# A change to a kernel

A Trainium2 kernel in raw Bass. Each change is traced through the code before it is run; then its result is given, and at the end why.

## The inputs

From the reference program:

~~~python
D_MODEL = 1024
BATCH = 1
SEQ = 256
DEPTH = 2
DEC_BATCH = 8
DEC_SEQ = 8
PAST_LEN = 2048
PAGE_SIZE = 128
BRANCH_W = D_MODEL
N_BRANCH = 3
D_FF = ((8 * D_MODEL // 3 + 127) // 128) * 128
CHUNK = 128
EPS = 1e-6
RET_HEADS = 8
RET_DK = BRANCH_W // RET_HEADS
RET_DV = BRANCH_W // RET_HEADS
RET_GN_EPS = 1e-5
ROPE_BASE = 10000.0
SSM_HEADDIM = 64
SSM_HEADS = BRANCH_W // SSM_HEADDIM
SSM_GROUPS = 2
SSM_STATE = 128
CONV_W = 4
CONV_DIM = BRANCH_W + 2 * SSM_GROUPS * SSM_STATE
RWKV_HEADDIM = 64
RWKV_HEADS = BRANCH_W // RWKV_HEADDIM
LORA_W = 64
LORA_A = 64
LORA_G = 128
RWKV_PROJ = 3 * BRANCH_W + LORA_W + LORA_A + LORA_G
RWKV_GN_EPS = 64e-5
N_MEM = 256
X_HEADS = 4
X_HEAD_DIM = D_MODEL // X_HEADS
RET_PROJ = 4 * BRANCH_W
SSM_PROJ = BRANCH_W + CONV_DIM + SSM_HEADS
GATE_PROJ = N_BRANCH * D_MODEL
PROJ = RET_PROJ + SSM_PROJ + RWKV_PROJ + GATE_PROJ
PROJ_SPLITS = [RET_PROJ, RET_PROJ + SSM_PROJ, RET_PROJ + SSM_PROJ + RWKV_PROJ]
~~~

The reference program's inputs, by name, type and shape:

~~~text
x_prompt: float32 [1, 256, 1024]
x_sample: float32 [8, 8, 1024]
mem_prompt: float32 [1, 256, 1024]
state_ret: float32 [2, 8, 8, 128, 128]
state_ssm: float32 [2, 8, 16, 64, 128]
state_conv: float32 [2, 8, 3, 1536]
state_rwkv: float32 [2, 8, 16, 64, 64]
state_shift: float32 [2, 8, 1, 3328]
cache_mem_k: float32 [2, 8, 256, 4, 256]
cache_mem_v: float32 [2, 8, 256, 4, 256]
ffa_norm: float32 [2, 1024]
ffa_w1: float32 [2, 1024, 2816]
ffa_w3: float32 [2, 1024, 2816]
ffa_w2: float32 [2, 2816, 1024]
mix_norm: float32 [2, 1024]
w_in: float32 [2, 1024, 13072]
ssm_conv_w: float32 [2, 4, 1536]
ssm_conv_b: float32 [2, 1536]
ssm_dt_bias: float32 [2, 16]
ssm_a_log: float32 [2, 16]
ssm_d: float32 [2, 16]
ssm_norm: float32 [2, 1024]
rwkv_mu: float32 [2, 3328]
rwkv_w0: float32 [2, 1024]
rwkv_w_w2: float32 [2, 64, 1024]
rwkv_a0: float32 [2, 1024]
rwkv_w_a2: float32 [2, 64, 1024]
rwkv_w_g2: float32 [2, 128, 1024]
rwkv_k_k: float32 [2, 1024]
rwkv_k_a: float32 [2, 1024]
rwkv_r_k: float32 [2, 16, 64]
rwkv_lnx_g: float32 [2, 1024]
rwkv_lnx_b: float32 [2, 1024]
w_branch: float32 [2, 3, 1024, 1024]
w_out: float32 [2, 1024, 1024]
xattn_norm: float32 [2, 1024]
mem_norm: float32 [2, 1024]
xattn_wq: float32 [2, 1024, 1024]
xattn_wk: float32 [2, 1024, 1024]
xattn_wv: float32 [2, 1024, 1024]
xattn_wo: float32 [2, 1024, 1024]
ffb_norm: float32 [2, 1024]
ffb_w1: float32 [2, 1024, 2816]
ffb_w3: float32 [2, 1024, 2816]
ffb_w2: float32 [2, 2816, 1024]
final_norm: float32 [1024]
~~~

## The kernel

This version passes the check below. Parts that the changes do not touch are left out, as marked.

~~~python
from contextlib import ExitStack, nullcontext
import math
import numpy as np
import concourse.bass as bass
from concourse import mybir
from concourse.alu_op_type import AluOpType as ALU
F32, F32R = mybir.dt.float32, mybir.dt.float32r
ACT = mybir.ActivationFunctionType
AX_X = mybir.AxisListType.X
P = 128
D = 1024
KT = D // P
L = 2
TP = 256
NS, SL = 8, 8
T = TP + NS * SL
DFF = 2816
FT = DFF // P
# ... lines 19 to 23 left out
CB = 12
RT = 26
C64 = 64
# ... lines 27 to 57 left out
FILLS = {"fill_rwkv": 0, "fill_ssd": 20}
# ... lines 59 to 62 left out
TOKQ = [0, 1, 8, 7]
# ... lines 64 to 96 left out
    seqrow = (np.arange(NS)[:, None] == np.arange(64)[None, :] // SL)
    c["seqrow"] = np.tile(seqrow.reshape(1, -1), (P, 1))
# ... lines 99 to 133 left out
class Marks:
    def __init__(self, sem, names):
        self.sem = sem
        self.value = {n: i + 1 for i, n in enumerate(names)}
        self.hits = 0
        assert len(self.value) == len(names)
    def hit(self, name):
        self.hits += 1
        assert self.value[name] == self.hits, (name, self.value[name], self.hits)
        return self.hits
class Engine:
# ... lines 145 to 150 left out
    def mark(self, ins, marks, name):
        value = marks.hit(name)
        ins.then_inc(marks.sem, 1)
        self.eng.wait_ge(marks.sem, value)
# ... lines 155 to 167 left out
IN_PAIRS = [0, 4, 1, 5, 2, 6, 3, 7]
TBS = [(0, 128), (128, 128), (256, 64)]
# ... lines 170 to 173 left out
def rwkv_steps(engine):
    out = []
    for c in range(NCH + 1):
# ... lines 177 to 194 left out
        add("sa", "V")
        add("out", "P")
        add("done", "V")
    if engine == "V":
        out += two_ahead("only", "updated", KT)
    if engine == "P":
# ... lines 201 to 220 stand in the diff
        return ["silu"] + [("tr", tb) for tb in range(3)]
    out = ["qd"] if engine == "V" else []
    out += [("tr", tb) for tb in range(3)]
    steps = [(tb, q) for tb in range(3) for q in range(2)]
    for m in range(6):
        out += [(*steps[m], "score")]
# ... lines 227 to 231 left out
UNITS = [("p", t, hd) for t in range(2) for hd in range(NX)] + [("s", b, 0) for b in SAMPLES]
def att_steps(engine):
    n = len(UNITS)
    first, step = {"P": ([("v", 0), ("v", 1), ("s", 0)], lambda u: [("s", u + 1), ("t", u), ("o", u)]),
# ... lines 236 to 248 left out
def build(nc, ins, outs):
    with ExitStack() as ctx:
        def sem(name):
            return ctx.enter_context(nc.semaphore(name))
# ... lines 253 to 265 left out
        gp = ctx.enter_context(nc.psum_tensor("gemm_banks", [P, RING, 512], F32))
        mp = ctx.enter_context(nc.psum_tensor("mixer_banks", [P, 4, 512], F32))
        def bank(k):
            return mp[:, k, :] if k < 4 else gp[:, k - 4, :]
# ... lines 270 to 283 left out
        def split(v, *dims):
            if len(dims) < 2:
                return v
            names = "abcdef"[:len(dims)]
            return v.rearrange(f"p ({' '.join(names)}) -> p {' '.join(names)}", **dict(zip(names, dims)))
        def K(name, lo=0, hi=P):
            a, n = CONST[name]
            return const[lo:hi, a:a + n]
        def PR(name, i=0, parts=P):
            a, _ = PF[name]
            if isinstance(i, int):
                return par[0:parts, a + i:a + i + 1]
            return par[0:parts, bass.ds(i + a, 1)]
        def rep(v, n):
            return v.unsqueeze(1).to_broadcast([v.shape[0], n, v.shape[1]])
        def head_rows(hh):
            return slice(64 * hh, 64 * hh + 64)
        def each(v, n):
            return v.unsqueeze(len(v.shape)).to_broadcast([*v.shape, n])
# ... lines 303 to 307 left out
        R = Region(0, X0)
# ... lines 309 to 315 left out
        R = Region(0, X0)
        merged = R(KT, T)
        gtmp = R(2, T)
        R = Region(2 * KT * T, X0)
# ... lines 320 to 323 left out
        R = Region(0, 6 * KT * T)
# ... lines 325 to 329 left out
        R = Region(6 * KT * T + KT * NMEM, X0)
# ... lines 331 to 334 left out
        R = Region()
        mixed = R(RT, T)
        S = split(flat(mixed)[:, 24 * T:24 * T + KT * C64], KT, C64)
# ... lines 338 to 365 left out
        R = Region(0, AW - KT * T)
        xc = R(CB, T)
        z = R(KT, T)
        taps = R(CB, CW)
        sst = R(D)
        assert R.at >= 4 * KT * T
        dts = R(10, T)
# ... lines 373 to 379 stand in the diff
        seg, sco = R(2, 4, P), R(2, 4, P)
        ytok = R(D)
        Cm = R(2, NS, C64)
        bm, cbm = R(2, 2, P), R(2, P)
        dg = R(NS + 2, 16)
        sroot, sinv = R(T), R(T)
        assert R.at <= AW - KT * T - CB * (NS + 1) * 3
# ... lines 387 to 392 stand in the diff
        qkvg = R(32, T)
        ktok, vtk = R(3, D), R(3, D)
        pt = R(2, 4 * P)
        Sr = R(NS, KT, P)
        rtab = R(2560)
        rb_back = split(rtab[:, 0:KT * T], KT, T)
# ... lines 399 to 411 left out
        gated, own_act, own_dve = sem("gated"), sem("own_act"), sem("own_dve")
# ... lines 413 to 417 left out
        dma = {n: (sem(n), 16 * c) for n, c in
# ... lines 419 to 426 left out
        final_root, final_inv, final_done = (sem(f"final_{n}") for n in ("root", "inv", "done"))
# ... lines 428 to 443 left out
        rw = {e: marks(f"rwkv_{n}", rwkv_steps(e)) for e, n in (("P", "products"), ("V", "vector"), ("A", "copies"))}
# ... lines 445 to 448 left out
        cv_v = marks("conv_filtered", list(range(CB)))
        cv_a = marks("conv_silu", list(range(CB)))
        ss = {e: marks(f"ssd_{n}", ssd_steps(e)) for e, n in (("P", "products"), ("V", "vector"), ("A", "scalar"))}
        rt = {e: marks(f"ret_{n}", ret_steps(e)) for e, n in (("P", "products"), ("V", "vector"), ("A", "scalar"))}
        gate_open = marks("gate_sigmoids", [1, 2])
        at = {e: marks(f"att_{n}", att_steps(e)) for e, n in (("P", "products"), ("V", "vector"), ("A", "scalar"))}
# ... lines 455 to 457 left out
        def splits(eng, split_chunk, start, count, work, unit=RING, step=1, at_=0):
            def turn(i, c, whole):
                for d in range(step):
                    if d == at_:
                        work(i, c)
                    if whole or start + c + AHEAD + d in RANK:
                        split_chunk(i, unit, start + c + AHEAD + d)
# ... lines 465 to 480 left out
        def _(sp):
# ... lines 482 to 491 left out
            with sp.Fori(0, L) as layer:
                at8 = at2 = 0
                filled = []
                for name, count in SEGS:
# ... lines 496 to 502 left out
                    done = 0
                    if b == 0:
                        for c in range(RING):
                            load(layer, c, src, c, None)
                        done = RING
                    if name in FILLS:
                        filled = [(FILLS[name] + c, b + c) for c in range(count)]
# ... lines 510 to 536 left out
        def _(pool):
# ... lines 538 to 549 left out
            def fill(seg, start, end):
                for c in range(start, end):
                    weights(0, RING, BASE[seg] + c)
            with pool.Fori(0, L) as l:
                n = 0
                pool.dma_start(par[:], ins["par"][l]).then_inc(dma["par_here"][0], 16)
                pool.dma_start(sh_in, ins["shift"][l]).then_inc(dma["shift_here"][0], 16)
# ... lines 557 to 559 left out
                pool.wait_ge(n_full.sem, n_full.value[("mix", PARTS[-1])])
                pool.dma_start(lora_w, ins["lora"][l]).then_inc(dma["lora_here"][0], 16)
                pool.dma_start(outs["x"], x).then_inc(dma["x_stored"][0], 16)
                fill("rwkv", AHEAD, RT // 2)
                arrived(pool, l, "x_stored")
                pool.dma_start(conv_s, ins["conv"][l]).then_inc(dma["conv_here"][0], 16)
                fill("rwkv", RT // 2, RT)
                fill("fill_rwkv", 0, AHEAD)
                pool.wait_ge(pre_v.sem, pre_v.value["mixed"])
                pool.dma_start(outs["shift"][l], sh_out).then_inc(dma["shift_stored"][0], 16)
                fill("fill_rwkv", AHEAD, PREP_FILLS + AHEAD)
                for g in GROUPS:
                    pool.wait_ge(rw["V"].sem, rw["V"].value[(NCH - 1, "done", g)])
                n += save(outs["p_rwkv"][l], S)
                for b in SAMPLES:
                    pool.dma_start(sample_state(b), ins["rwkv"][l, b]).then_inc(dma["rwkv_states_here"][0], 16)
                pool.wait_ge(rw["V"].sem, rw["V"].value[("updated", KT - 1)])
# ... lines 577 to 586 left out
                pool.wait_ge(hn_v.sem, hn_v.value[("rw", "done")])
                pool.dma_start(z, outs["fill"][:, 0:KT]).then_inc(dma["z_back"][0], 16)
                for b in SAMPLES:
                    pool.dma_start(ssS[:, b], ins["ssm"][l, b]).then_inc(dma["ssd_states_here"][0], 16)
                pool.wait_ge(conv_kept, 1)
                n += save(outs["p_conv"][l], conv_p)
                n += save(outs["s_conv"][l], conv_s)
                fill("fill_ssd", AHEAD, 20)
                for c in range(AHEAD):
                    weights(0, RING, BASE["ret"] + c)
# ... lines 597 to 606 stand in the diff
                pool.dma_start(qkvg[:, 16:32], outs["fill"][:, KT:3 * KT]).then_inc(dma["vg_back"][0], 16)
                pool.dma_start(rtab, ins["rettab"]).then_inc(dma["rettab_here"][0], 16)
                for b in SAMPLES:
                    pool.dma_start(Sr[:, b], ins["ret"][l, b]).then_inc(dma["ret_states_here"][0], 16)
                pool.wait_ge(rt["V"].sem, rt["V"].value[(1, 1, "out")])
                n += save(outs["p_ret"][l], Sp)
                for b in SAMPLES:
                    b = b // 2 + 4 * (b % 2)
                    pool.wait_ge(rt["V"].sem, rt["V"].value[("update", b % 4)])
# ... lines 616 to 618 left out
                pool.dma_start(gates[:, 1:3].rearrange("p a b t -> p (a b) t"),
                               outs["fill"][:, 3 * KT:5 * KT]).then_inc(dma["gates_back"][0], 16)
                arrived(pool, l, "stored", n)
                pool.wait_ge(hn_v.sem, hn_v.value[("ret", "done")])
                arrived(pool, l, "ssd_stored")
                arrived(pool, l, "x_stored")
                pool.dma_start(rb_back, outs["ssd"]).then_inc(dma["ssd_back"][0], 16)
                pool.dma_start(x, outs["x"]).then_inc(dma["x_back"][0], 16)
                pool.dma_start(mem, ins["mem"]).then_inc(dma["mem_here"][0], 16)
                def load_kv(b):
                    pool.dma_start(kc[b % 4], ins["kc"][l, b]).then_inc(dma[f"kv_here{b % 4}"][0], 16)
                    pool.dma_start(vc[b % 4], ins["vc"][l, b]).then_inc(dma[f"kv_here{b % 4}"][0], 16)
# ... lines 631 to 637 left out
                pool.wait_ge(low_here.sem, low_here.value[("xattn", PARTS[-1])])
                load_kv(2)
                arrived(pool, l, "stored", n)
                pool.wait_ge(at["P"].sem, at["P"].value[("v", 1)])
                load_kv(3)
                for b in SAMPLES[4:]:
                    pool.wait_ge(at["P"].sem, at["P"].value[("o", 8 + b - 4)])
# ... lines 645 to 652 left out
        def _(pe):
            mm, tr = nc.tensor.matmul, nc.tensor.transpose
# ... lines 655 to 715 left out
            def fill(seg, count):
                for c in range(filled[seg], filled[seg] + count):
                    pos = BASE[seg] + c
                    pe.wait_ge(weights_high, RANK[pos] + 1)
                    if seg == "fill_ssd":
                        pe.wait_ge(psum_free, RING + pos)
                    elif c < 2:
                        pe.wait_ge(psum_free, RING + BASE["rwkv"] + RT - 2)
                    else:
                        pe.wait_ge(psum_free, RING + pos - 1)
                    slot, dst = RANK[pos] % AHEAD, fill_bank(seg, c)
                    for k in range(KT):
                        w = slice(k * P, (k + 1) * P)
                        mm(dst, w_high[:, slot, w], in_high[:, k], start=(k == 0), stop=False)
                        mm(dst, w_high[:, slot, w], in_low[:, k], start=False, stop=False)
                    pe.wait_ge(weights_split, RANK[pos] + 1)
                    for k in range(KT):
                        w = slice(k * P, (k + 1) * P)
                        ins_ = mm(dst, w_low[:, slot, w], in_high[:, k], start=False, stop=(k == KT - 1))
                        if k == 0:
                            ins_.then_inc(high_used, 1)
                    ins_.then_inc(chunk_done, 1)
                filled[seg] += count
# ... lines 739 to 765 left out
            def sums(marks_, name, table, src, n=T, waits=(), at_=0):
                for m, v in waits:
                    pe.wait_ge(m, v)
                for k in range(KT):
                    ins_ = mm(mp[:, at_, 0:n], table, src(k), start=(k == 0), stop=(k == KT - 1))
                ins_.then_inc(marks_.sem, 1)
                marks_.hit(name)
            def norm(tag, sq, n=T):
                sums(n_sum, tag, K("ones"), lambda k: sq[:, k, :], n, [(n_sq.sem, n_sq.value[tag])],
                     1 if tag == "mem" else 0)
            def hit(ins_, m, name):
                ins_.then_inc(m.sem, 1)
                m.hit(name)
            def need(m, name):
                pe.wait_ge(m.sem, m.value[name])
# ... lines 781 to 809 left out
            def rwkv():
# ... lines 811 to 816 left out
                V, A, M = rw["V"], rw["A"], rw["P"]
# ... lines 818 to 823 left out
                for c in range(NCH + 1):
# ... lines 825 to 859 left out
                    if c == NCH:
                        arrived(pe, layer, "rwkv_states_here")
                        for g in GROUPS:
                            def read(p, q):
                                for b in SAMPLES:
                                    for hh in range(2):
                                        r_ = head_rows(hh)
                                        ins_ = mm(split(view(g, 2, 0, 128)[r_, q], 2, C64)[:, :, b * SL:(b + 1) * SL],
                                                  sample_state(b)[r_, p], AR[r_, p, c, :, b * SL:(b + 1) * SL],
                                                  start=True, stop=True)
                                return ins_
# ... lines 871 to 899 left out
                for p in range(KT):
# ... lines 901 to 905 left out
                    hit(mm(st, Btokbd[:, p], SAx[:, p % 2].rearrange("p a b -> p (a b)"), start=False, stop=True),
                        M, ("update", p))
                need(V, ("updated", KT - 1))
                headnorm("rw", Bt, E, "bones")
                fill("fill_rwkv", 4)
# ... lines 911 to 929 stand in the diff
                        tr(bank(2)[0:n, g * P:(g + 1) * P], xc[:, 8 + g, tc], K("ident"))
                    for g in range(2):
# ... lines 932 to 966 stand in the diff
                                rows = slice(32 * (b // 4), 32 * (b // 4) + 32)
                                ins_ = mm(bank(g)[rows, 0:512], Cm[:, g, b, rows], ssS[:, b, g * 512:(g + 1) * 512],
# ... lines 969 to 1006 stand in the diff
                arrived(pe, layer, "vg_back")
                for tb, (c0, n) in enumerate(TBS):
                    if tb:
                        need(V, ("tr", tb - 1))
                        need(A, ("tr", tb - 1))
# ... lines 1012 to 1017 left out
                def score(m):
                    tb, q = steps[m]
                    c0, n = TBS[tb]
                    if m >= 2:
                        need(V, (*steps[m - 2], "score"))
                    for j in range(4):
                        hd = 4 * q + j
# ... lines 1025 to 1027 left out
                def out(m):
# ... lines 1029 to 1033 left out
                    for j in range(4):
                        hd = 4 * q + j
# ... lines 1036 to 1051 left out
                def read(q):
                    for b in (0, 4, 1, 5, 2, 6, 3, 7):
                        qm, h = (qm01, qm23)[b % 4 // 2][:, b % 2], b // 4
                        for j in range(4):
                            ins_ = mm(bank(6 + q)[32 * j:32 * j + 32, h * P:(h + 1) * P], qm[:, 4 * q + j, 32 * h:32 * h + 32],
                                      Sr[:, b, 4 * q + j], start=(b == 0), stop=(b % 4 == 3),
                                      tile_position=(0, 32 * j), skip_group_check=True)
                    hit(ins_, M, ("read", q))
# ... lines 1060 to 1069 left out
                for j in range(4):
                    need(V, ("only", j))
                    need(V, (2, 1, "out") if j < 2 else ("update", j - 2))
                    for hd in range(8):
                        for h in range(2):
                            rows = slice(32 * h, 32 * h + 32)
# ... lines 1076 to 1082 left out
            def attention():
                V, A, M = at["V"], at["A"], at["P"]
                pe.wait_ge(psum_free, evacuated["xq"])
                def run(name, u):
# ... lines 1087 to 1091 left out
                    kind, a, hd = UNITS[u]
# ... lines 1093 to 1140 left out
                for name, u in att_steps("P"):
# ... lines 1142 to 1177 left out
        def _(act_):
            A_ = Engine(act_, own_act)
            f = nc.scalar.activation
            def need(m, name):
                act_.wait_ge(m.sem, m.value[name])
            def rsqrt(root, sums_, inv, m, name):
                A_(f(root, sums_, ACT.Ln, bias=K("eps")[:, 0:1], scale=1.0 / D))
                A_.mark(f(inv, root, ACT.Exp, scale=-0.5), m, name)
# ... lines 1186 to 1240 left out
            def fill(seg, count):
                for c in range(filled[seg], filled[seg] + count):
                    i, pos = FILLS[seg] + c, BASE[seg] + c
                    act_.wait_ge(chunk_done, pos + 1)
                    if i >= STAGES:
                        act_.wait_ge(fill_stored[i % STAGES], 16 * (i // STAGES))
                    f(stage[:, i % STAGES], fill_bank(seg, c), ACT.Copy).then_inc(psum_free, 1)
                    weights(0, RING, pos + AHEAD)
                filled[seg] += count
# ... lines 1250 to 1299 left out
            def rwkv():
# ... lines 1301 to 1303 left out
                V, A, M = rw["V"], rw["A"], rw["P"]
# ... lines 1305 to 1334 left out
            def ssm_columns():
                V, A = ss["V"], ss["A"]
# ... lines 1337 to 1346 left out
                for c in range(1 + CB):
# ... lines 1348 to 1350 left out
                    here = gp[:, (b + c) % RING]
                    if c == 0:
                        f(dts[0:16, 1], here[0:16, 0:T], ACT.Identity, bias=PR("dt_bias", 0, 16)).then_inc(psum_free, 1)
                    else:
                        f(taps[:, c - 1, 3:3 + TP], here[:, 0:TP], ACT.Copy)
                        f(taps_s[:, c - 1, :, 3:], here[:, TP:T].rearrange("p (b t) -> p b t", t=SL),
                          ACT.Copy).then_inc(psum_free, 1)
# ... lines 1358 to 1370 left out
                act_.wait_ge(psum_free, evacuated["ssm"])
                f(conv_p, taps[:, :, TP:TP + 3], ACT.Copy)
                f(conv_s, taps_s[:, :, :, SL:], ACT.Copy).then_inc(conv_kept, 1)
                silus(1 + CB)
                arrived(act_, layer, "z_back")
                A_.mark(f(z, z, ACT.Silu), A, "z")
# ... lines 1377 to 1399 stand in the diff
                act_.wait_ge(psum_free, evacuated["ret"])
                A_.mark(f(qkvg[:, 24:32], qkvg[:, 24:32], ACT.Silu), A, "silu")
                for tb, (c0, n) in enumerate(TBS):
                    need(M, ("tr", tb))
                    A_(f(vtk[0:n, tb, 0:512], bank(6)[0:n, 0:512], ACT.Copy))
                    A_.mark(f(vtk[0:n, tb, 512:1024], bank(7)[0:n, 0:512], ACT.Copy), A, ("tr", tb))
                headnorm("ret", hsq, hroot, K("eps")[:, 1:2])
            def merge_gates():
                b = BASE["gates"]
                flat_gates = gates.rearrange("p a b t -> p (a b) t")
                def sigmoid(i, c):
                    act_.wait_ge(chunk_done, i * RING + (b + c + 1))
                    f(flat_gates[:, i * RING + c, :], gp[:, c % RING, 0:T], ACT.Sigmoid).then_inc(psum_free, 1)
                stream("gates", sigmoid)
            def gate(j):
                A_.mark(f(gates[:, j], gates[:, j], ACT.Sigmoid), gate_open, j)
            def attention():
                V, A, M = at["V"], at["A"], at["P"]
                for name, u in att_steps("A"):
# ... lines 1419 to 1496 left out
        def _(dve):
            V_ = Engine(dve, own_dve)
            tt, ts, stt = nc.vector.tensor_tensor, nc.vector.tensor_scalar, nc.vector.scalar_tensor_tensor
            copy = nc.vector.tensor_copy
            def need(m, name):
                dve.wait_ge(m.sem, m.value[name])
# ... lines 1503 to 1659 left out
            def rwkv():
                V, A, M = rw["V"], rw["A"], rw["P"]
# ... lines 1662 to 1715 left out
                def only(p):
                    if p >= 2:
                        need(M, ("update", p - 2))
                    V_(tt(Vx[:, p % 2], rep(Vc[:, p], NS), each(K("seqcol"), C64), ALU.mult))
                    V_.mark(tt(SAx[:, p % 2], rep(SAc[:, p], NS), each(K("seqcol"), C64), ALU.mult), V, ("only", p))
# ... lines 1721 to 1743 left out
            def ssm_columns():
                V, A = ss["V"], ss["A"]
                D_ = lambda k: dts[0:16, k]
# ... lines 1747 to 1763 left out
                V_(tt(D_(6), D_(6), D_(4), ALU.mult))
                V_(tt(D_(1), D_(6), D_(2), ALU.add))
                V_(ts(D_(2), D_(1), dts[0:16, 9, 0:1], -1.0, ALU.mult, ALU.mult))
                V_(nc.vector.tensor_tensor_scan(D_(0), K("reset128", 0, 16), D_(2), 0.0, ALU.mult, ALU.add))
                cp, lp = (D_(k)[:, 0:TP].rearrange("p (c t) -> p c t", t=P) for k in (0, 7))
# ... lines 1769 to 1774 stand in the diff
                V_(tt(D_(7), D_(7), D_(1), ALU.mult))
                id16 = K("ident", 0, 16)[:, 0:16]
                V_(tt(dg[0:16, 0:2], each(D_(8)[:, P - 1:TP:P], 16), rep(id16, 2), ALU.mult))
                V_.mark(tt(dg[0:16, 2:], each(D_(8)[:, TP + SL - 1:T:SL], 16), rep(id16, NS), ALU.mult), V, "small")
                for i in range(4, CB):
                    convolve(i)
            def ssd():
# ... lines 1782 to 1862 stand in the diff
                V_(tt(qd[:, :, 0:P], qkvg[:, 0:8, P:TP], qtab, ALU.mult))
                for b in SAMPLES:
                    ins_ = tt(qd[:, :, P + b * SL:P + (b + 1) * SL], qkvg[:, 0:8, TP + b * SL:TP + (b + 1) * SL],
                              qtab[:, :, 0:SL], ALU.mult)
                    V_(ins_) if b < NS - 1 else V_.mark(ins_, V, "qd")
# ... lines 1868 to 1875 left out
                def score(m):
# ... lines 1877 to 1884 left out
                def out(m):
                    tb, q = steps[m]
                    c0, n = TBS[tb]
# ... lines 1888 to 1920 left out
                def only(j):
                    if j >= 2:
                        need(M, ("update", j - 2))
                    V_.mark(ts(ktok[0:64, j % 2], ktok[0:64, 2], K("own4", 0, 64)[:, j:j + 1], None, ALU.mult), V, ("only", j))
                only(0)
                only(1)
                for j in range(4):
# ... lines 1928 to 1930 left out
                    for h in range(2):
                        s2 = Sr[:, j + 4 * h].rearrange("p a b -> p (a b)").rearrange("p (a b) -> p a b", b=512)
# ... lines 1933 to 1948 left out
            def attention():
                V, A, M = at["V"], at["A"], at["P"]
                for name, u in att_steps("V"):
                    kind, a, hd = UNITS[u]
# ... lines 1953 to 2092 left out
    outs = {k: nc.dram_tensor("out_" + k, v, F32, kind="ExternalOutput").ap() for k, v in shapes.items()}
# ... lines 2094 to 2109 left out
~~~

## The check

Each version is built for the chip and then run in the instruction-level simulator with its race detector on. The run must end, and the outputs must be finite and agree with the reference within bounds. A version can fail by a data race, a semaphore race, a deadlock, NaN or inf, wrong values, a read of memory that it has not written, or a refusal by the build. The simulator fills memory that was never written with NaN and refuses most reads of bytes that still belong to an earlier tile. The race detector takes semaphore waits and drains, with what follows from them, as order. Queue order serves between TensorE's matmuls and transposes, except in the row-tile case below; on another engine it does not order a compute instruction's write after an earlier compute instruction's read, whatever the distance. It also counts as data races, when nothing orders them, two engines on one PSUM bank and 32-partition quadrant, reads included; two matmuls from different row tiles of one tiling mode into one bank and quadrant; and two Pool instructions in which different Q7 cores both read or both write the same 16 partitions, the cores being counted from each operand's start partition. A wait on an engine's compute instruction covers its earlier compute instructions. Most reads of SBUF or PSUM bytes last written under another tensor's name are refused, padding included.

## Change 1, to the kernel above

~~~diff
--- before.py
+++ after.py
@@ -201,20 +201,26 @@
         out += [("update", p) for p in range(KT)]
     return out
 def ssd_steps(engine):
-    ahead = lambda first, then: [(first, 0)] + [s for q in range(4) for s in ((first, q + 1), (then, q)) if s[1] < 4]
-    out = {"P": ["tok"], "V": ["x", "u", "dt", "small", "tok", "cm"], "A": ["e", "ln", "exps", "z"]}[engine]
+    out = {"P": ["tok"], "V": ["x", "u", "dt", "small", "tok", (0, "cumd")], "A": ["e", "ln", "exps", "z", "negated"]}[engine]
     for tb in range(3):
         if engine == "P":
-            out += [(tb, "tr")] + [(tb, *s) for s in ahead("cum", "y")] + [(tb, "read"), (tb, "yt")]
-            out += [(tb, "update")] if tb < 2 else [("update", j) for j in range(4)]
+            out += [(tb, "tr"), (tb, "cum", 0), (tb, "cum", 1), (tb, "y", 0), (tb, "cum", 2), (tb, "y", 1), (tb, "cum", 3),
+                    (tb, "read"), (tb, "y", 2), (tb, "y", 3)]
+            out += [(tb, "update")] if tb < 2 else []
+            out += [(tb, "yt")]
         if engine == "V":
-            out += [(tb, "cumd"), (tb, "tr")] + [(tb, *s) for s in ahead("seg", "score")]
-            out += [(tb, "y"), (tb, "yf")]
-            out += [(tb, "state")] if tb < 2 else [("only", 0), ("only", 1)] + [
-                s for j in range(4) for s in (("updated", 2 * j), ("updated", 2 * j + 1), ("only", j + 2)) if s != ("only", 4) and s != ("only", 5)]
+            out += [(tb, "tr"), (tb, "xw")] + [(tb, "score", q) for q in range(4)] + [(tb, "y")]
+            out += [(tb, "state"), (tb + 1, "cumd")] if tb < 2 else []
+            out += [(tb, "yf")] + (["cm"] if tb == 1 else [])
         if engine == "A":
-            out += [(tb, "tr")] + [(tb, "exp", q) for q in range(4)]
-    out += {"P": ["sum"], "V": ["gate", "done"], "A": ["sq", "root"]}[engine]
+            out += [(tb, "exp", 0), (tb, "exp", 1), (tb, "tr"), (tb, "exp", 2), (tb, "exp", 3)]
+    if engine == "P":
+        out += [("update", 0), "sum"] + [("update", j) for j in range(1, 4)]
+    if engine == "V":
+        out += ["gate", ("only", 0), ("only", 1), ("updated", 0), ("updated", 1), ("only", 2), ("updated", 2),
+                ("updated", 3), ("only", 3), "done"] + [("updated", t) for t in range(4, NS)]
+    if engine == "A":
+        out += ["sq", "root"]
     return out
 def ret_steps(engine):
     if engine == "A":
@@ -373,7 +379,7 @@
         rb = split(flat(dts)[:, 0:KT * T], KT, T)
         tok = R(3, 4, 16)
         elast = R(NS + 2, 16)
-        xtok, btok = R(D), R(2, P)
+        xdt, btok = R(D), R(2, P)
         ssS = R(NS, D)
         filtered = split(arena[:, R.at:R.at + 4 * CW], 4, CW)
         xw = R(D)
@@ -387,6 +393,7 @@
         in_samples = lambda v: v[:, 3 + TP:CW].rearrange("p (b t) -> p b t", t=3 + SL)
         taps_s = taps[:, :, 3 + TP:CW].rearrange("p a (b t) -> p a b t", t=3 + SL)
         cumd = split(flat(taps)[:, 0:16 * P], 16, P)
+        one_cum = dts[0:48, 4]
         R = Region(AW - KT * T - CB * (NS + 1) * 3, AW - KT * T)
         conv_s, conv_p = R(CB, NS, 3), R(CB, 3)
         R = Region(0, AW - KT * T)
@@ -597,10 +604,11 @@
                 pool.wait_ge(ss["V"].sem, ss["V"].value[(1, "state")])
                 n += save(outs["p_ssm"][l], sst)
                 for t, b in enumerate(IN_PAIRS):
+                    if t == NS // 2:
+                        pool.wait_ge(ss["V"].sem, ss["V"].value["done"])
+                        pool.dma_start(outs["ssd"], rb).then_inc(dma["ssd_stored"][0], 16)
                     pool.wait_ge(ss["V"].sem, ss["V"].value[("updated", t)])
                     n += save(outs["s_ssm"][l, b], ssS[:, b])
-                pool.wait_ge(ss["V"].sem, ss["V"].value["done"])
-                pool.dma_start(outs["ssd"], rb).then_inc(dma["ssd_stored"][0], 16)
                 for s in range(STAGES):
                     pool.wait_ge(fill_stored[s], 16 * (3 * KT // STAGES))
                 arrived(pool, l, "stored", n)
@@ -911,19 +919,14 @@
                 need(hn_a, ("rw", "root"))
             def ssd():
                 V, A, M = ss["V"], ss["A"], ss["P"]
-                need(V, "small")
-                for tb, (c0, n) in enumerate(TBS):
-                    for q in range(4):
-                        at_ = (4 * tb + q) * 16
-                        ins_ = tr(bank(0)[0:n, at_:at_ + 16], dts[0:16, TOKQ[q], c0:c0 + n], K("ident", 0, 16)[:, 0:16])
-                ins_ = mm(bank(1)[:, 0:(NS + 2) * 16], K("ones", 0, 16), dg[0:16].rearrange("p a b -> p (a b)"),
-                          start=True, stop=True)
-                hit(ins_, M, "tok")
-                fill("fill_ssd", 1)
-                need(V, "cm")
-                for tb, (c0, n) in enumerate(TBS):
+                def turn(tb):
+                    c0, n = TBS[tb]
                     tc = slice(c0, c0 + n)
-                    need(V, "tok") if tb == 0 else need(V, (tb - 1, "state"))
+                    if tb == 0:
+                        need(cv_a, CB - 1)
+                        need(V, "tok")
+                    else:
+                        need(V, (tb - 1, "y"))
                     for k in range(8):
                         tr(bank(k // 4)[0:n, (k % 4) * P:(k % 4 + 1) * P], xc[:, k, tc], K("ident"))
                     for g in range(2):
@@ -932,35 +935,35 @@
                         at_ = (2 + g) * P
                         ins_ = mm(bank(2)[0:n, at_:at_ + n], xc[:, 8 + g, tc], xc[:, 10 + g, tc], start=True, stop=True)
                     hit(ins_, M, (tb, "tr"))
-                    fill("fill_ssd", 1)
-                    need(V, (tb, "tr"))
-                    for q in range(4):
-                        def cum(q):
-                            if q == 0:
-                                need(V, (tb, "cumd"))
-                            if q >= 2:
-                                need(V, (tb, "seg", q - 2))
-                            for j in range(4):
-                                ins_ = mm(bank(4 + q % 2)[0:n, j * P:j * P + n], K("ones", 0, 16)[:, 0:n],
-                                          cumd[0:16, 4 * q + j, 0:n], start=True, stop=True)
-                            hit(ins_, M, (tb, "cum", q))
-                        if q == 0:
-                            cum(0)
-                        if q < 3:
-                            cum(q + 1)
-                        if q in (0, 2):
-                            fill("fill_ssd", 1)
-                        need(V, (tb, "score", q))
-                        for j in range(4):
-                            hd = 4 * q + j
-                            ins_ = mm(bank((3, 6)[q // 2])[0:n, (hd % 8) * 64:(hd % 8 + 1) * 64], sco[0:n, q % 2, j, 0:n],
-                                      xtok[0:n, hd * 64:(hd + 1) * 64], start=True, stop=True)
-                        hit(ins_, M, (tb, "y", q))
+                def cum(tb, q):
+                    c0, n = TBS[tb]
+                    if q < 2:
+                        need(V, (tb, "cumd"))
+                        need(A, "negated") if tb == 0 else need(V, (tb - 1, "state"))
+                    else:
+                        need(A, (tb, "exp", q - 2))
+                    here = bank(4 + q % 2)[0:n, :].rearrange("p (a b) -> p a b", b=P)[:, :, 0:n]
+                    hit(mm(here, one_cum[:, c0:c0 + n], cumd[0:48, 4 * q:4 * q + 4, 0:n], start=True, stop=True),
+                        M, (tb, "cum", q))
+                def y(tb, q):
+                    n = TBS[tb][1]
+                    need(V, (tb, "score", q))
+                    if tb and q == 0:
+                        need(V, (tb - 1, "yf"))
+                    for j in range(4):
+                        hd = 4 * q + j
+                        ins_ = mm(bank((3, 6)[q // 2])[0:n, (hd % 8) * 64:(hd % 8 + 1) * 64], sco[0:n, q % 2, j, 0:n],
+                                  xdt[0:n, hd * 64:(hd + 1) * 64], start=True, stop=True)
+                    hit(ins_, M, (tb, "y", q))
+                def read(tb):
+                    c0, n = TBS[tb]
+                    need(V, (tb, "xw"))
                     if tb == 2:
                         arrived(pe, layer, "ssd_states_here")
+                        need(V, "cm")
                     for g in range(2):
                         if tb < 2:
-                            ins_ = mm(bank(g)[0:n, 0:512], xc[:, 10 + g, tc], sst[:, g * 512:(g + 1) * 512],
+                            ins_ = mm(bank(g)[0:n, 0:512], xc[:, 10 + g, c0:c0 + n], sst[:, g * 512:(g + 1) * 512],
                                       start=True, stop=True)
                         else:
                             for b in IN_PAIRS:
@@ -969,38 +972,72 @@
                                           start=(b % 4 == 0), stop=(b % 4 == 3), tile_position=(0, 32 * (b // 4)),
                                           skip_group_check=True)
                     hit(ins_, M, (tb, "read"))
-                    fill("fill_ssd", 1)
+                def update(tb):
+                    n = TBS[tb][1]
+                    need(A, (tb, "exp", 3))
+                    for g in range(2):
+                        ins_ = mm(bank(4 + g)[:, 0:512], btok[0:n, g], xw[0:n, g * 512:(g + 1) * 512],
+                                  start=True, stop=True)
+                    hit(ins_, M, (tb, "update"))
+                def turn_back(tb):
+                    n = TBS[tb][1]
                     need(V, (tb, "y"))
                     for k in range(8):
-                        ins_ = tr(bank(k // 4)[:, (k % 4) * P:(k % 4) * P + n], ytok[0:n, k * P:(k + 1) * P],
+                        ins_ = tr(bank((3, 6)[k // 4])[:, (k % 4) * P:(k % 4) * P + n], ytok[0:n, k * P:(k + 1) * P],
                                   K("ident", 0, n)[:, 0:n])
                     hit(ins_, M, (tb, "yt"))
+                def sample_update(j):
+                    need(V, ("only", j))
+                    if j == 1:
+                        need(V, (2, "yf"))
+                    if j:
+                        need(V, ("updated", 2 * j - 2))
+                    for g in range(2):
+                        for h in range(2):
+                            rows = slice(32 * h, 32 * h + 32)
+                            ins_ = mm(bank((4, 0, 2)[(2 * j + h) % 3] + g)[:, 0:512], bm[rows, j % 2, g],
+                                      xw[rows, g * 512:(g + 1) * 512], start=True, stop=True, tile_position=(32 * h, 0))
+                    hit(ins_, M, ("update", j))
+                need(V, "small")
+                for tb, (c0, n) in enumerate(TBS):
+                    for q in range(1, 4):
+                        at_ = (4 * tb + q) * 16
+                        ins_ = tr(bank(0)[0:n, at_:at_ + 16], dts[0:16, TOKQ[q], c0:c0 + n], K("ident", 0, 16)[:, 0:16])
+                ins_ = mm(bank(1)[:, 0:(NS + 2) * 16], K("ones", 0, 16), dg[0:16].rearrange("p a b -> p (a b)"),
+                          start=True, stop=True)
+                hit(ins_, M, "tok")
+                fill("fill_ssd", 1)
+                for tb in range(3):
+                    turn(tb)
+                    fill("fill_ssd", 1)
+                    cum(tb, 0)
+                    cum(tb, 1)
+                    fill("fill_ssd", 1)
+                    y(tb, 0)
+                    cum(tb, 2)
+                    y(tb, 1)
+                    cum(tb, 3)
+                    fill("fill_ssd", 1)
+                    read(tb)
+                    y(tb, 2)
+                    y(tb, 3)
                     if tb < 2:
-                        for g in range(2):
-                            ins_ = mm(bank(4 + g)[:, 0:512], btok[0:n, g], xw[0:n, g * 512:(g + 1) * 512],
-                                      start=True, stop=True)
-                        hit(ins_, M, (tb, "update"))
-                        fill("fill_ssd", 1)
-                    else:
-                        for j in range(4):
-                            need(V, ("only", j))
-                            if j == 1:
-                                need(V, (2, "yf"))
-                            if j:
-                                need(V, ("updated", 2 * j - 2))
-                            if j in (1, 3):
-                                fill("fill_ssd", 1)
-                            for g in range(2):
-                                for h in range(2):
-                                    rows = slice(32 * h, 32 * h + 32)
-                                    ins_ = mm(bank((4, 2, 0)[(2 * j + h) % 3] + g)[:, 0:512], bm[rows, j % 2, g],
-                                              xw[rows, g * 512:(g + 1) * 512], start=True, stop=True, tile_position=(32 * h, 0))
-                            hit(ins_, M, ("update", j))
-                fill("fill_ssd", 2)
+                        update(tb)
+                    fill("fill_ssd", 1)
+                    turn_back(tb)
+                fill("fill_ssd", 1)
+                sample_update(0)
+                fill("fill_ssd", 1)
+                for k in range(KT):
+                    if k == 0:
+                        need(A, "sq")
+                    ins_ = mm(bank(6)[:, 0:T], K("ones"), z[:, k, :], start=(k == 0), stop=(k == KT - 1))
+                hit(ins_, M, "sum")
+                for j in range(1, 4):
+                    sample_update(j)
+                    fill("fill_ssd", 1)
+                fill("fill_ssd", 20 - filled["fill_ssd"])
                 need(V, ("updated", NS - 1))
-                fill("fill_ssd", 20 - filled["fill_ssd"])
-                sums(M, "sum", K("ones"), lambda k: z[:, k, :], T, [(A.sem, A.value["sq"])])
-                need(V, "done")
             def retention():
                 V, A, M = rt["V"], rt["A"], rt["P"]
                 pe.wait_ge(psum_free, evacuated["ret"])
@@ -1377,23 +1414,30 @@
                 nc.scalar.preload_act_table_set("exp_and_others")
             def ssd():
                 V, A, M = ss["V"], ss["A"], ss["P"]
+                need(cv_v, CB - 1)
+                A_.mark(f(cumd[32:48], each(K("ident", 32, 48)[:, 32:48], P), ACT.Copy, scale=-1.0), A, "negated")
                 fill("fill_ssd", 1)
                 for tb, (c0, n) in enumerate(TBS):
-                    need(M, (tb, "tr"))
-                    A_(f(xtok[0:n, 0:512], bank(0)[0:n, 0:512], ACT.Copy))
-                    A_.mark(f(xtok[0:n, 512:1024], bank(1)[0:n, 0:512], ACT.Copy), A, (tb, "tr"))
                     fill("fill_ssd", 1)
                     for q in range(4):
-                        need(V, (tb, "seg", q))
-                        A_.mark(f(seg[0:n, q % 2, :, 0:n], seg[0:n, q % 2, :, 0:n], ACT.Exp), A, (tb, "exp", q))
-                        if q in (0, 2):
+                        if q == 2:
+                            need(V, (tb, "tr"))
+                            A_.mark(f(btok[0:n], bank(2)[0:n, 0:2 * P].rearrange("p (a b) -> p a b", b=P), ACT.Copy), A, (tb, "tr"))
+                        need(M, (tb, "cum", q))
+                        if q >= 2:
+                            need(V, (tb, "score", q - 2))
+                        here, s = bank(4 + q % 2)[0:n, :].rearrange("p (a b) -> p a b", b=P)[:, :, 0:n], seg[0:n, q % 2, :, 0:n]
+                        A_(f(s, here, ACT.Relu, scale=-1.0))
+                        A_.mark(f(s, s, ACT.Exp, scale=-1.0), A, (tb, "exp", q))
+                        if q % 2:
                             fill("fill_ssd", 1)
-                    fill("fill_ssd", 2 if tb < 2 else 1)
-                fill("fill_ssd", 20 - filled["fill_ssd"])
+                    fill("fill_ssd", 1)
+                fill("fill_ssd", 2)
                 need(V, "gate")
                 A_.mark(f(z, xc[:, 0:8], ACT.Square), A, "sq")
                 need(M, "sum")
-                rsqrt(sroot, mp[:, 0, 0:T], sinv, A, "root")
+                rsqrt(sroot, bank(6)[:, 0:T], sinv, A, "root")
+                fill("fill_ssd", 20 - filled["fill_ssd"])
             def retention():
                 V, A, M = rt["V"], rt["A"], rt["P"]
                 arrived(act_, layer, "vg_back")
@@ -1769,6 +1813,9 @@
                 cs, ls = (D_(k)[:, TP:T].rearrange("p (c t) -> p c t", t=SL) for k in (0, 7))
                 V_(tt(lp, each(cp[:, :, P - 1], P), cp, ALU.subtract))
                 V_.mark(tt(ls, each(cs[:, :, SL - 1], SL), cs, ALU.subtract), V, "dt")
+                V_(nc.vector.memset(one_cum, 0.0))
+                V_(nc.vector.memset(one_cum[0:16], 1.0))
+                V_(copy(one_cum[32:48], D_(0)))
                 convolve(2)
                 convolve(3)
                 need(A, "exps")
@@ -1782,81 +1829,87 @@
                 V, A, M = ss["V"], ss["A"], ss["P"]
                 D_ = lambda k: dts[0:16, k]
                 id16 = K("ident", 0, 16)[:, 0:16]
+                def spread(tb):
+                    c0, n = TBS[tb]
+                    if tb:
+                        need(M, (tb - 1, "cum", 3))
+                    V_.mark(tt(cumd[0:16, :, 0:n], rep(D_(0)[:, c0:c0 + n], 16), each(id16, n), ALU.mult), V, (tb, "cumd"))
+                def only(j):
+                    if j >= 2:
+                        need(M, ("update", j - 2))
+                    V_.mark(ts(bm[0:64, j % 2], btok[0:64], K("own4", 0, 64)[:, j:j + 1], None, ALU.mult), V, ("only", j))
+                def updated(t):
+                    b = IN_PAIRS[t]
+                    s3 = split(ssS[:, b], 16, C64)
+                    V_(tt(s3, s3, each(elast[:, 2 + b], C64), ALU.mult))
+                    need(M, ("update", t // 2))
+                    s2 = split(ssS[:, b], 2, 512)
+                    added = (gp[:, 0:2, :], mp[:, 0:2, :], mp[:, 2:4, :])[t % 3]
+                    V_.mark(tt(s2, s2, added, ALU.add), V, ("updated", t))
                 need(M, "tok")
-                V_(copy(tok[:, 0:2], bank(0)[:, 0:128].rearrange("p (a b c) -> p a b c", b=4, c=16)))
-                V_(copy(tok[0:64, 2], bank(0)[0:64, 128:192].rearrange("p (b c) -> p b c", c=16)))
+                V_(copy(tok[:, 0:2, 1:4], bank(0)[:, 0:128].rearrange("p (a b c) -> p a b c", b=4, c=16)[:, :, 1:4]))
+                V_(copy(tok[0:64, 2, 1:4], bank(0)[0:64, 128:192].rearrange("p (b c) -> p b c", c=16)[:, 1:4]))
                 V_.mark(copy(elast, bank(1)[:, 0:(NS + 2) * 16].rearrange("p (a b) -> p a b", b=16)), V, "tok")
+                spread(0)
                 V_(nc.vector.memset(sst, 0.0))
-                need(cv_a, CB - 1)
-                for g in range(2):
-                    ins_ = tt(Cm[:, g], rep(xc[:, 10 + g, TP:T], NS), split(K("seqrow"), NS, C64), ALU.mult)
-                    V_(ins_) if g == 0 else V_.mark(ins_, V, "cm")
                 for tb, (c0, n) in enumerate(TBS):
-                    V_.mark(tt(cumd[0:16, :, 0:n], rep(D_(0)[:, c0:c0 + n], 16), each(id16, n), ALU.mult), V, (tb, "cumd"))
                     need(M, (tb, "tr"))
-                    V_(copy(btok[0:n], bank(2)[0:n, 0:2 * P].rearrange("p (a b) -> p a b", b=P)))
-                    V_(tt(cbm[0:n, :, 0:n], bank(2)[0:n, 2 * P:4 * P].rearrange("p (a b) -> p a b", b=P)[:, :, 0:n],
-                          rep(K("ssdmask", 0, n) if tb < 2 else K("s_ssdmask", 0, 64), 2), ALU.mult))
-                    need(A, (tb, "tr"))
-                    x3, w3 = (split(v, 16, C64)[0:n] for v in (xtok, xw))
-                    V_.mark(tt(w3, x3, each(tok[0:n, tb, 3], C64), ALU.mult), V, (tb, "tr"))
-                    def decays(q):
-                        need(M, (tb, "cum", q))
-                        for j in range(4):
-                            ins_ = ts(seg[0:n, q % 2, j, 0:n], bank(4 + q % 2)[0:n, j * P:j * P + n],
-                                      tok[0:n, tb, 0, 4 * q + j:4 * q + j + 1], 0.0, ALU.subtract, ALU.min)
-                            V_(ins_) if j < 3 else V_.mark(ins_, V, (tb, "seg", q))
+                    heads8 = lambda v: v.rearrange("p (a b) -> p a b", b=C64)
+                    for g in range(2):
+                        V_(tt(heads8(xdt[0:n, g * 512:(g + 1) * 512]), heads8(bank(g)[0:n, 0:512]),
+                              each(tok[0:n, tb, 1, 8 * g:8 * g + 8], C64), ALU.mult))
+                    V_.mark(tt(cbm[0:n, :, 0:n], bank(2)[0:n, 2 * P:4 * P].rearrange("p (a b) -> p a b", b=P)[:, :, 0:n],
+                               rep(K("ssdmask", 0, n) if tb < 2 else K("s_ssdmask", 0, 64), 2), ALU.mult), V, (tb, "tr"))
+                    for g in range(2):
+                        ins_ = tt(heads8(xw[0:n, g * 512:(g + 1) * 512]), heads8(bank(g)[0:n, 0:512]),
+                                  each(tok[0:n, tb, 3, 8 * g:8 * g + 8], C64), ALU.mult)
+                        V_(ins_) if g == 0 else V_.mark(ins_, V, (tb, "xw"))
                     for q in range(4):
-                        if q == 0:
-                            decays(0)
-                        if q < 3:
-                            decays(q + 1)
                         need(A, (tb, "exp", q))
                         if q >= 2:
                             need(M, (tb, "y", q - 2))
-                        for j in range(4):
-                            ins_ = stt(sco[0:n, q % 2, j, 0:n], seg[0:n, q % 2, j, 0:n],
-                                       tok[0:n, tb, 1, 4 * q + j:4 * q + j + 1], cbm[0:n, q // 2, 0:n], ALU.mult, ALU.mult)
-                            V_(ins_) if j < 3 else V_.mark(ins_, V, (tb, "score", q))
+                        V_.mark(tt(sco[0:n, q % 2, :, 0:n], seg[0:n, q % 2, :, 0:n], rep(cbm[0:n, q // 2, 0:n], 4), ALU.mult),
+                                V, (tb, "score", q))
+                    y3 = split(ytok, 16, C64)[0:n]
                     need(M, (tb, "read"))
-                    y3 = split(ytok, 16, C64)[0:n]
+                    for g in range(2):
+                        V_(tt(y3[:, 8 * g:8 * g + 8], heads8(bank(g)[0:n, 0:512]), each(tok[0:n, tb, 2, 8 * g:8 * g + 8], C64),
+                              ALU.mult))
+                    need(M, (tb, "y", 3))
                     for g in range(2):
                         yg = y3[:, 8 * g:8 * g + 8]
-                        V_(tt(yg, bank(g)[0:n, 0:512].rearrange("p (a b) -> p a b", b=C64),
-                              each(tok[0:n, tb, 2, 8 * g:8 * g + 8], C64), ALU.mult))
-                        ins_ = tt(yg, yg, bank((3, 6)[g])[0:n, 0:512].rearrange("p (a b) -> p a b", b=C64), ALU.add)
+                        ins_ = tt(yg, yg, heads8(bank((3, 6)[g])[0:n, 0:512]), ALU.add)
                         V_(ins_) if g == 0 else V_.mark(ins_, V, (tb, "y"))
-                    need(M, (tb, "yt"))
-                    for k in range(8):
-                        xk = xc[:, k, c0:c0 + n]
-                        ins_ = stt(xk, xk, PR("ssm_d", k), bank(k // 4)[:, (k % 4) * P:(k % 4) * P + n], ALU.mult, ALU.add)
-                        V_(ins_) if k < 7 else V_.mark(ins_, V, (tb, "yf"))
                     if tb < 2:
                         need(M, (tb, "update"))
                         s3 = split(sst, 16, C64)
                         V_(tt(s3, s3, each(elast[:, tb], C64), ALU.mult))
                         V_.mark(tt(split(sst, 2, 512), split(sst, 2, 512), gp[:, 0:2, :], ALU.add), V, (tb, "state"))
-                    else:
-                        def only(j):
-                            if j >= 2:
-                                need(M, ("update", j - 2))
-                            V_.mark(ts(bm[0:64, j % 2], btok[0:64], K("own4", 0, 64)[:, j:j + 1], None, ALU.mult),
-                                    V, ("only", j))
-                        only(0)
-                        only(1)
-                        for t, b in enumerate(IN_PAIRS):
-                            s3 = split(ssS[:, b], 16, C64)
-                            V_(tt(s3, s3, each(elast[:, 2 + b], C64), ALU.mult))
-                            need(M, ("update", t // 2))
-                            s2 = split(ssS[:, b], 2, 512)
-                            added = (gp[:, 0:2, :], mp[:, 2:4, :], mp[:, 0:2, :])[t % 3]
-                            V_.mark(tt(s2, s2, added, ALU.add), V, ("updated", t))
-                            if t % 2 and t // 2 + 2 < 4:
-                                only(t // 2 + 2)
+                        spread(tb + 1)
+                    need(M, (tb, "yt"))
+                    for k in range(8):
+                        xk = xc[:, k, c0:c0 + n]
+                        ins_ = stt(xk, xk, PR("ssm_d", k), bank((3, 6)[k // 4])[:, (k % 4) * P:(k % 4) * P + n], ALU.mult, ALU.add)
+                        V_(ins_) if k < 7 else V_.mark(ins_, V, (tb, "yf"))
+                    if tb == 1:
+                        for g in range(2):
+                            ins_ = tt(Cm[:, g], rep(xc[:, 10 + g, TP:T], NS), split(K("seqrow"), NS, C64), ALU.mult)
+                            V_(ins_) if g == 0 else V_.mark(ins_, V, "cm")
                 need(A, "z")
                 V_.mark(tt(xc[:, 0:8], xc[:, 0:8], z, ALU.mult), V, "gate")
+                need(A, (2, "tr"))
+                only(0)
+                only(1)
+                updated(0)
+                updated(1)
+                only(2)
+                updated(2)
+                updated(3)
+                only(3)
                 need(A, "root")
                 scale_all(rb, xc, "ssm_norm", sinv, "done", V)
+                for t in range(4, NS):
+                    updated(t)
             def retention():
                 V, A, M = rt["V"], rt["A"], rt["P"]
                 arrived(dve, layer, "rettab_here")
~~~

### Trace

1. Hunks in order.
- `ssd_steps`: new mark lists for P, V and A.
- Names: `xtok` becomes `xdt` (same size), and `one_cum = dts[0:48, 4]` is added.
- Pool: the `rb` store moves between the fourth and fifth sample saves.
- PE: split into `turn`, `cum`, `y`, `read`, `update`, `turn_back`, `sample_update`. `cum` is one K=48 product per q. `yt` moves to banks 3/6 and the sum to bank 6.
- ACT: writes `cumd[32:48]` and `btok`, and does Relu then Exp from banks 4/5 into `seg`.
- DVE: builds `one_cum` during the columns phase; `spread(0)` has no `cv_a` wait before it in `ssd`; dt is folded into `xdt`; the tail is reordered.

2. Mark order, since `hit` asserts it.
- PE code per tb gives tr, cum0, cum1, y0, cum2, y1, cum3, read, y2, y3, update (tb<2), yt. The list agrees. The tail update0, sum, update1..3 agrees.
- DVE gives tr, xw, score0..3, y, state, next cumd, yf, and cm at tb=1. It ends gate, only0, only1, updated0, updated1, only2, updated2, updated3, only3, done, updated4..7. This matches.
- ACT gives negated, then exp0, exp1, tr, exp2, exp3 per tb, then sq, root. This matches.

3. Fill counts.
- PE: 1 + 3·4 = 13, then two more make 15, three in the sample loop make 18, and the rest makes 20.
- ACT: 1 + 3·(1+2+1) = 13, then 2 make 15, and 5 follow `root`.
- Each PE fill waits for the previous evacuation. The fifteen before `sum` need fourteen from ACT, which has issued fifteen. Fills after `sum` are served once `root` is past, and `root` needs only `sum`. No cycle shows.

4. Other deadlock candidates.
- V `updated(2)` needs `update 1`, which follows `sum`. `sum` needs `sq`, which needs `gate`, already marked.
- PE `sample_update(3)` needs `updated 4`; V reaches it after `done`, and it needs `update 2`, already issued.
- At tb=0, `cum3` needs exp1, exp3 needs cum3 and score1, and `update` needs exp3. Nothing waits backwards.

5. Arithmetic. The product gives out[i,h,t] = Σ 1·cum[h,t] + Σ cum[h,i]·(−1) = cum_t − cum_i. Relu with scale −1 then Exp with scale −1 gives exp(min(cum_t − cum_i, 0)), the removed expression. The tok row 1 factor depends only on i, so putting it in `xdt` is equal. `tok` row 0 is neither written nor read now.

6. Could rows 16..31 of `cumd` bring NaN? They hold old `taps` values through the same arena view. CW = 259 + 88 = 347, so 2048 columns lie inside the first six of twelve chunks. `one_cum` is zeroed there, and zero times a finite value is zero. The taps fed the convolutions, so they are finite. The output is 4·128 = 512 fp32, one bank, and start partitions 0 and 32 are quadrant starts.

7. `one_cum` reuses row 4 after `D_(6)*D_(4)`, a V read already waited on by `V_`. Whether the hidden ACT `exps` lines touch row 4 is not shown. `rb` overwrites that row only after `root`, which is behind all `cum` products.

8. PSUM reuse.
- Bank 2: ACT copies `btok` after V's cbm mark. `turn(1)` needs (0,y), which is behind exp3 and so behind ACT's `tr`.
- Banks 4/5: `cum` q≥2 waits exp q−2, the next block waits `state`, and `update` waits exp3.
- Banks 3/6: `turn_back` waits `y`, and the next `y` waits `yf`.
- Bank 6 for the sum: `sq` implies `gate`, which follows `yf`.
- Sample banks for t=0..7 are 4,0,2,4,0,2,4,0 (each with its successor). Job 1 waits `updated 0` and `yf`. Job 2 waits `updated 2`, covering t=1 and t=2. Job 3 waits `updated 4`, covering t=3 and t=4. V's `added` tuple has the same rotation. The row tiles h=0 and h=1 never share a bank in one job.

9. SBUF reuse.
- `seg` q0 of the next tb: ACT waits `cum`, which waits V's cumd, which follows all scores.
- `xw`: `state` waited `update`. `xdt` and `sco`: V waited y3. `ytok`: V waited `yt`.
- `btok`: ACT waits V tr, hence M tr, which is behind the PE update.
- `bm`: `only(0)` follows `need(A, (2, "tr"))`.
- The Pool `rb` store waits `done`, and later `updated` steps touch only `ssS`.

10. The removed `need(cv_a, CB - 1)` on DVE guarded more than `Cm`. `cumd` lies on `taps`. ACT reads `taps` in `f(conv_p, taps[:, :, TP:TP + 3], ACT.Copy)` and `f(conv_s, taps_s...)`, then runs `silus(1 + CB)`. The last `cv_a` hit comes out of that call, so the old wait covered both copies.

11. What orders the new `spread(0)` write of `cumd[0:16, :, 0:128]` after those reads? It covers columns 0..2047 on partitions 0..15. Chunk 0's kept columns 256..258 lie inside, so the bytes overlap.
- In `ssd`, V's preceding waits are `need(M, "tok")` and its own marks. PE reaches `tok` from `need(V, "small")`, and `small` comes before convolve 4..11, so neither leads to the ACT copies.
- The printed waiter on `conv_kept` is Pool.
- `negated` on ACT is behind the `z` mark's wait, so ACT's own write is safe. PE's `need(cv_a, CB - 1)` is in `turn(0)`, after `tok`. V meets it only through (0,tr), after `spread(0)` was issued.

12. Could convolve supply the order? `filtered` has four slots, so convolve(11) plausibly waits for silu 7; those lines are left out. `silus(1 + CB)` takes a progress argument, which suggests that the loop runs earlier silus before the copies. Silu 7 would then precede them and give no cover. Only if silu 7 were deferred behind the copies would the edge exist. The Trainium skill describes the engines as independent processors ordered only by semaphores ("The engines are independent processors"), so closeness in time is no help.

13. Weighing. Marks, fills, banks and arithmetic close. The exposed place is V's `spread(0)` against ACT's `conv_p`/`conv_s` reads of `taps`, once covered by the removed `cv_a` wait. No printed line replaces it, though hidden convolve/silu waits might. The forecast is a data race in SBUF, with moderate confidence.

Verdict before the run: it fails with a data race (chance of passing: 46 in 100).

### Result

The version passed the check.

## Why change 1 passed

A near version failed with a data race:

~~~text
PsumBankConflict: PSUM bank conflict (core 0): Activation READ(mixer_banks) and the earlier DVE READ(mixer_banks) both use PSUM bank 6, partitions 0-31, and nothing orders them: the earlier instruction is DVE instruction #692 and engine Activation is only synchronized with DVE instructions through #687.
Prior Instruction I-13588 : DVE TensorTensor wait:S[own_dve]>=58 out=[dt.float32@arena_set+30244:[[34952, 128], [1, 256]]] in=[dt.float32@mixer_banks_set+1280:[[2048, 128], [1, 256]], dt.float32@const_set+2576:[[3440, 128], [0, 2], [1, 128]]] op=AluOpType.mult  update:S[ssd_vector]++1
[cut]
~~~

From that version to this one:

~~~diff
--- before.py
+++ after.py
@@ -214,5 +214,5 @@
             out += [(tb, "yf")] + (["cm"] if tb == 1 else [])
         if engine == "A":
-            out += [(tb, "tr")] + [(tb, "exp", q) for q in range(4)]
+            out += [(tb, "exp", 0), (tb, "exp", 1), (tb, "tr"), (tb, "exp", 2), (tb, "exp", 3)]
     if engine == "P":
         out += [("update", 0), "sum"] + [("update", j) for j in range(1, 4)]
@@ -1419,8 +1419,9 @@
                 fill("fill_ssd", 1)
                 for tb, (c0, n) in enumerate(TBS):
-                    need(M, (tb, "tr"))
-                    A_.mark(f(btok[0:n], bank(2)[0:n, 0:2 * P].rearrange("p (a b) -> p a b", b=P), ACT.Copy), A, (tb, "tr"))
                     fill("fill_ssd", 1)
                     for q in range(4):
+                        if q == 2:
+                            need(V, (tb, "tr"))
+                            A_.mark(f(btok[0:n], bank(2)[0:n, 0:2 * P].rearrange("p (a b) -> p a b", b=P), ACT.Copy), A, (tb, "tr"))
                         need(M, (tb, "cum", q))
                         if q >= 2:
@@ -1897,4 +1898,5 @@
                 need(A, "z")
                 V_.mark(tt(xc[:, 0:8], xc[:, 0:8], z, ALU.mult), V, "gate")
+                need(A, (2, "tr"))
                 only(0)
                 only(1)
~~~

The easiest place to break was bank 2. It holds the transposed columns that ACT copies into `btok` and, from column 256, the products that DVE masks into `cbm`. Before the change DVE made both reads. Now ACT makes the `btok` copy, so two engines read one bank and quadrant.

The near version put the copy behind `need(M, (tb, "tr"))` alone, which orders it after the transposes but not against DVE. Its message names a DVE `TensorTensor` reading `mixer_banks_set+1280`, that is 2·512 + 256, with a mask from `const_set` and an update of `ssd_vector`. This is the `cbm` multiply marked `(tb, "tr")`. Both accesses are reads, so no data dependency is involved. The deciding rule is in the message and the PSUM page alike: two engines on one bank and quadrant need an order, reads included. The message's "bank 6" is physical; `bank(2)` is the same bank.

This version waits `need(V, (tb, "tr"))`, the mark on that multiply. DVE's following `xw` work reads only banks 0 and 1. PE rewrites bank 2 in the next `turn` after `need(V, (tb - 1, "y"))`, which is behind `exp 3` and so behind the copy. `need(A, (2, "tr"))` before `only(0)` adds nothing on this path, since DVE already waited `(2, "exp", 3)`.

On a chip. No chip run of this version is shown, and a pass in the simulator leaves that open.

The trace in hindsight. Steps 11 to 13 misjudged `spread(0)` against the ACT copies of `taps`; step 11 listed DVE's preceding waits without those in left-out lines, the ones inside `convolve` among them. Step 12 weighed both orders of silu 7 and leaned to the one without an edge, on the form of one call, "`silus(1 + CB)` takes a progress argument". The lines that settle it are left out. Printed code leaves the other order open. DVE runs `convolve(2)` and `convolve(3)`, then `need(A, "exps")`, and only then `convolve(4)` to `convolve(11)`, while `filtered` has four slots. That fits silus held back until after `exps`, but does not show whether silu 7 falls before or after the `conv_p` and `conv_s` copies. If it falls after them, and a slot wait before `convolve(11)`, hence before `spread(0)`, would order the write. This is possible, not shown. The pass shows only that the detector found an order.

Step 8 did close the real risk, with "ACT copies `btok` after V's cbm mark", but without quoting the wait or naming the read-read rule, and step 13 did not rank it. The passing version does not have the forecast race by the detector's account.

To carry over. When a PSUM read moves to another engine, check it against every other engine's read of that bank and quadrant, even of disjoint columns; waiting for the producer does not order two readers.
